# A new step schedule for the last differential-attention head, with its probability transposes moved to the block path

A Trainium2 kernel in raw Bass, reviewed for correctness before it was run.

## The reference

~~~python
import math
import jax, jax.numpy as jnp
from jax import lax
import numpy as np
D_MODEL = 2048
BATCH = 1
SEQ = 128
DEPTH = 1
DEC_BATCH = 1
DEC_SEQ = 512
PAST_LEN = 256
GRID_W = 64
Q_BLOCK = 128
ROPE_THETA = 10000.0
EPS = 1e-6
H_A = 8
DK_A = 64
DV_A = 2 * DK_A
H_B = 8
KV_B = 2
DH_B = 128
G_B = H_B // KV_B
A_Q = H_A * 2 * DK_A
A_K = H_A * 2 * DK_A
A_V = H_A * DV_A
A_G = H_A * DV_A
B_Q = H_B * DH_B
B_K = KV_B * DH_B
B_V = KV_B * DH_B
B_G = H_B * DH_B
D_IN = A_Q + A_K + A_V + A_G + B_Q + B_K + B_V + B_G
D_MIX = A_V + B_Q
SPLIT_POINTS = [int(s) for s in np.cumsum([A_Q, A_K, A_V, A_G, B_Q, B_K, B_V])]
kernel_name = "hymba_diff_gqa_diffusion_step"
def rms_norm(x, g):
    xf = x.astype(jnp.float32)
    y = xf * lax.rsqrt(jnp.mean(xf * xf, axis=-1, keepdims=True) + EPS)
    return (y * g.astype(jnp.float32)).astype(x.dtype)
def adaln(cond, w_ada_l, b_ada_l):
    mod = jax.nn.silu(cond) @ w_ada_l + b_ada_l
    return jnp.split(mod, 3, axis=-1)
def axial_rope(n_tok, rot_dim):
    n_rows = n_tok // GRID_W
    rows = jnp.repeat(jnp.arange(n_rows, dtype=jnp.float32), GRID_W)
    cols = jnp.tile(jnp.arange(GRID_W, dtype=jnp.float32), n_rows)
    quarter = rot_dim // 4
    inv_freq = 1.0 / (ROPE_THETA ** (jnp.arange(quarter, dtype=jnp.float32) / quarter))
    ang = jnp.concatenate([rows[:, None] * inv_freq, cols[:, None] * inv_freq], axis=-1)
    return jnp.cos(ang), jnp.sin(ang)
def apply_rope(x, cos, sin):
    shape = (1, cos.shape[0]) + (1,) * (x.ndim - 3) + (cos.shape[1],)
    cos = cos.reshape(shape)
    sin = sin.reshape(shape)
    xf = x.astype(jnp.float32)
    x1, x2 = jnp.split(xf, 2, axis=-1)
    out = jnp.concatenate([x1 * cos - x2 * sin, x1 * sin + x2 * cos], axis=-1)
    return out.astype(x.dtype)
def sweep_query_blocks(attend, q):
    b, lq = q.shape[:2]
    nb = lq // Q_BLOCK
    qb = jnp.moveaxis(q.reshape((b, nb, Q_BLOCK) + q.shape[2:]), 1, 0)
    out = lax.map(attend, qb)
    out = jnp.moveaxis(out, 0, 1)
    return out.reshape((b, lq) + out.shape[3:])
def diff_attention(q, k, v, lam):
    scale = 1.0 / math.sqrt(DK_A)
    def attend(qb):
        s = jnp.einsum('bqhcd,bshcd->bhcqs', qb, k).astype(jnp.float32) * scale
        p = jax.nn.softmax(s, axis=-1)
        p = p[:, :, 0] - lam[None, :, None, None] * p[:, :, 1]
        return jnp.einsum('bhqs,bshe->bqhe', p.astype(v.dtype), v)
    return sweep_query_blocks(attend, q)
def gqa_attention(q, k, v):
    b, lq = q.shape[:2]
    q = q.reshape(b, lq, KV_B, G_B, DH_B)
    scale = 1.0 / math.sqrt(DH_B)
    def attend(qb):
        s = jnp.einsum('bqkgd,bskd->bkgqs', qb, k).astype(jnp.float32) * scale
        p = jax.nn.softmax(s, axis=-1)
        return jnp.einsum('bkgqs,bskd->bqkgd', p.astype(v.dtype), v)
    out = sweep_query_blocks(attend, q)
    return out.reshape(b, lq, H_B, DH_B)
def mixer_inputs(h, w_in_l, q_norm_l, k_norm_l):
    b, n = h.shape[:2]
    z = h @ w_in_l
    qa, ka, va, ga, qb, kb, vb, gb = jnp.split(z, SPLIT_POINTS, axis=-1)
    qa = qa.reshape(b, n, H_A, 2, DK_A)
    ka = ka.reshape(b, n, H_A, 2, DK_A)
    va = va.reshape(b, n, H_A, DV_A)
    qb = rms_norm(qb.reshape(b, n, H_B, DH_B), q_norm_l)
    kb = rms_norm(kb.reshape(b, n, KV_B, DH_B), k_norm_l)
    vb = vb.reshape(b, n, KV_B, DH_B)
    return qa, ka, va, ga, qb, kb, vb, gb
def mixer_outputs(oa, ob, ga, gb, subln_l, lam_init, w_out_l):
    b, n = oa.shape[:2]
    oa = rms_norm(oa, subln_l) * (1.0 - lam_init)
    o = jnp.concatenate([oa.reshape(b, n, A_V) * jax.nn.silu(ga),
                         ob.reshape(b, n, B_Q) * jax.nn.silu(gb)], axis=-1)
    return o @ w_out_l
def diff_lambda(lq1, lk1, lq2, lk2, lam_init):
    f = jnp.float32
    return (jnp.exp(jnp.sum(lq1.astype(f) * lk1.astype(f), axis=-1))
            - jnp.exp(jnp.sum(lq2.astype(f) * lk2.astype(f), axis=-1)) + lam_init)
def setup_inputs(seed: int = 0) -> dict:
    key = jax.random.key(seed)
    ks = jax.random.split(key, 24)
    f = jnp.float32
    nrm = lambda k, s: jax.random.normal(k, s, f)
    d = D_MODEL
    return {
        "x_prompt": nrm(ks[0], (BATCH, SEQ, d)),
        "x_sample": nrm(ks[1], (DEC_BATCH, DEC_SEQ, d)),
        "cache_diff_k": nrm(ks[2], (DEC_BATCH, DEPTH, PAST_LEN, H_A, 2 * DK_A)),
        "cache_diff_v": nrm(ks[3], (DEC_BATCH, DEPTH, PAST_LEN, H_A, DV_A)),
        "cache_gqa_k": nrm(ks[4], (DEC_BATCH, DEPTH, PAST_LEN, KV_B, DH_B)),
        "cache_gqa_v": nrm(ks[5], (DEC_BATCH, DEPTH, PAST_LEN, KV_B, DH_B)),
        "c": nrm(ks[6], (DEC_BATCH, d)),
        "c_ctx": nrm(ks[7], (d,)),
        "w_ada": nrm(ks[8], (DEPTH, d, 3 * d)) * (0.5 * d ** -0.5),
        "b_ada": nrm(ks[9], (DEPTH, 3 * d)) * 0.02,
        "g_norm": 1.0 + 0.05 * nrm(ks[10], (DEPTH, d)),
        "w_in": nrm(ks[11], (DEPTH, d, D_IN)) * d ** -0.5,
        "lam_q1": nrm(ks[12], (DEPTH, H_A, DK_A)) * 0.1,
        "lam_k1": nrm(ks[13], (DEPTH, H_A, DK_A)) * 0.1,
        "lam_q2": nrm(ks[14], (DEPTH, H_A, DK_A)) * 0.1,
        "lam_k2": nrm(ks[15], (DEPTH, H_A, DK_A)) * 0.1,
        "subln_g": 1.0 + 0.05 * nrm(ks[16], (DEPTH, DV_A)),
        "q_norm_g": 1.0 + 0.05 * nrm(ks[17], (DEPTH, DH_B)),
        "k_norm_g": 1.0 + 0.05 * nrm(ks[18], (DEPTH, DH_B)),
        "w_out": nrm(ks[19], (DEPTH, D_MIX, d)) * D_MIX ** -0.5,
        "g_final": 1.0 + 0.05 * nrm(ks[20], (d,)),
    }
def reference(x_prompt, x_sample, cache_diff_k, cache_diff_v, cache_gqa_k, cache_gqa_v,
              c, c_ctx, w_ada, b_ada, g_norm, w_in, lam_q1, lam_k1, lam_q2, lam_k2,
              subln_g, q_norm_g, k_norm_g, w_out, g_final):
    xp = x_prompt
    xs = x_sample
    bp, n_ctx = xp.shape[:2]
    bs, n_lat = xs.shape[:2]
    n_past = cache_diff_k.shape[2]
    cos_a, sin_a = axial_rope(n_lat, DK_A)
    cos_b, sin_b = axial_rope(n_lat, DH_B)
    st_dk, st_dv, st_gk, st_gv = [], [], [], []
    for l in range(DEPTH):
        lam_init = 0.8 - 0.6 * math.exp(-0.3 * l)
        lam = diff_lambda(lam_q1[l], lam_k1[l], lam_q2[l], lam_k2[l], lam_init)
        shift, scale, gate = adaln(c_ctx[None, None, :], w_ada[l], b_ada[l])
        h = rms_norm(xp, g_norm[l]) * (1.0 + scale) + shift
        qa, ka, va, ga, qb, kb, vb, gb = mixer_inputs(h, w_in[l], q_norm_g[l], k_norm_g[l])
        oa = diff_attention(qa, ka, va, lam)
        ob = gqa_attention(qb, kb, vb)
        xp = xp + gate * mixer_outputs(oa, ob, ga, gb, subln_g[l], lam_init, w_out[l])
        st_dk.append(ka.reshape(bp, n_ctx, H_A, 2 * DK_A))
        st_dv.append(va)
        st_gk.append(kb)
        st_gv.append(vb)
        shift, scale, gate = adaln(c[:, None, :], w_ada[l], b_ada[l])
        h = rms_norm(xs, g_norm[l]) * (1.0 + scale) + shift
        qa, ka, va, ga, qb, kb, vb, gb = mixer_inputs(h, w_in[l], q_norm_g[l], k_norm_g[l])
        qa = apply_rope(qa, cos_a, sin_a)
        ka = apply_rope(ka, cos_a, sin_a)
        qb = apply_rope(qb, cos_b, sin_b)
        kb = apply_rope(kb, cos_b, sin_b)
        ka_all = jnp.concatenate([ka, cache_diff_k[:, l].reshape(bs, n_past, H_A, 2, DK_A)], axis=1)
        va_all = jnp.concatenate([va, cache_diff_v[:, l]], axis=1)
        kb_all = jnp.concatenate([kb, cache_gqa_k[:, l]], axis=1)
        vb_all = jnp.concatenate([vb, cache_gqa_v[:, l]], axis=1)
        oa = diff_attention(qa, ka_all, va_all, lam)
        ob = gqa_attention(qb, kb_all, vb_all)
        xs = xs + gate * mixer_outputs(oa, ob, ga, gb, subln_g[l], lam_init, w_out[l])
    y_prompt = rms_norm(xp, g_final)
    y_sample = rms_norm(xs, g_final)
    new_diff_k = jnp.stack(st_dk, axis=1)
    new_diff_v = jnp.stack(st_dv, axis=1)
    new_gqa_k = jnp.stack(st_gk, axis=1)
    new_gqa_v = jnp.stack(st_gv, axis=1)
    return (y_prompt, y_sample, new_diff_k, new_diff_v, new_gqa_k, new_gqa_v)
_drawn_inputs = setup_inputs
def setup_inputs(seed=0):
    import zlib
    import numpy as np
    out = dict(_drawn_inputs(seed))
    spreads = {}
    factors = {'cache_diff_k': 2.778,
     'cache_gqa_k': 8.0,
     'cache_gqa_v': 8.0,
     'lam_q1': 6.767,
     'lam_k1': 6.133,
     'lam_q2': 8.0,
     'lam_k2': 8.0,
     'subln_g': 8.0,
     'q_norm_g': 8.0}
    for name, (base, spread) in spreads.items():
        noise = np.random.default_rng([zlib.crc32(name.encode()), seed]).standard_normal(out[name].shape)
        drawn = base * np.exp(spread * noise) if base else spread * noise
        out[name] = __import__('jax').numpy.asarray(drawn.astype(out[name].dtype))
    for name, factor in factors.items():
        out[name] = (out[name] * factor).astype(out[name].dtype)
    return out
~~~

## The kernel before

This version passed the check below.

Parts that the change does not touch are left out, as marked.

~~~python
import math
from contextlib import ExitStack
import numpy as np
import concourse.bass as bass
from concourse import mybir
F32 = mybir.dt.float32
F32R = mybir.dt.float32r
ALU = mybir.AluOpType
ACT = mybir.ActivationFunctionType
AX_X = mybir.AxisListType.X
P = 128
D_MODEL = 2048
KT = D_MODEL // P
TILES = 5
LAT = 4
PAST = 2
NKEY = (LAT + PAST) * P
H_A, DK_A = 8, 64
H_B, KV_B, DH = 8, 2, 128
NCOL = 512
LAM_INIT = 0.8 - 0.6 * math.exp(0.0)
EPS = 1e-6
GRID_W = 64
A_COLS = 4 * H_A * DH
QB0 = A_COLS
KB0 = QB0 + H_B * DH
GB0 = KB0 + 2 * KV_B * DH
KV_IT = 0
G_IT = 1
D_IT = G_IT + H_B // 2
OUT_IT = D_IT + H_A
OUTS = D_MODEL // NCOL
Y_LEFT = D_MODEL // 2
Y_COLS = NCOL // 2
ITS = OUT_IT + OUTS
RING = 3
W_RING = 4
W_AHEAD = 3
W_LAST = W_RING + 2
RAW_RING = 2
ADA_RING = 6
GATE_EARLY = [9, 11, 13, 15]
GATE_LATE = [1, 2, 3, 4, 5, 7, 8, 9]
ADA_TILES = [2, 2, 4, 4, 4]
BLOCKS = len(ADA_TILES)
ADA_FIRST = [sum(ADA_TILES[:c]) for c in range(BLOCKS)]
ADA_LOADS = [2 * n for n in ADA_TILES]
ADA_LOAD0 = [sum(ADA_LOADS[:c]) for c in range(BLOCKS)]
HT_GROUPS = 4
FILL_COLS = 16
KV_QK_STEP = 13
SPLIT_K = 8
RANGES = [(0, 2), (2, 4), (4, SPLIT_K), (SPLIT_K, KT)]
SEGMENTS = [(it, k0, k1) for k0, k1 in RANGES for it in (KV_IT, G_IT)]
SEGMENTS += [(it, 0, KT) for it in range(G_IT + 1, ITS)]
PARTS = len(SEGMENTS) - ITS
COPIED, ADDED, LAST_ADDED = (0, 1), (2, 3, 4, 5), (6, 7)
ORDER = [(it, s) for it, k0, k1 in SEGMENTS for s in range(k0, k1)]
SEG_OF = [g for g, (it, k0, k1) in enumerate(SEGMENTS) for s in range(k0, k1)]
EARLY_PAIRS = (SPLIT_K + KT) // 2
OPEN = 4
FIRST_TILES, LATER_TILES = (0, 1, 2), (3, 4)
OPEN_UNITS = [(q, t) for tiles in (FIRST_TILES, LATER_TILES) for q in range(OPEN) for t in tiles]
OPEN_Z = [(SEG_OF[q], t) for q, t in OPEN_UNITS if q % 2]
def seg_start(q):
    return q == 0 or SEG_OF[q] != SEG_OF[q - 1]
def seg_end(q):
    return q == len(ORDER) - 1 or SEG_OF[q] != SEG_OF[q + 1]
def z_count(g, t):
    return OPEN_Z.index((g, t)) + 1 if g < 2 else TILES * g + t + 1
def chore_step(it, s):
    return s - SPLIT_K if it == G_IT else s
def z_turn(it, t):
    return TILES * (it + PARTS) + t + 1
MIX = list(range(H_A, H_A + H_B)) + list(range(H_A))
ROW_LAG = 3
N_SPILL = KT - 2
STEPS = {
    1: [("O", -1)], 3: [("QK", 0)], 4: [("S", 0)], 5: [("S", 1)], 6: [("T", 0)], 7: [("S", 2), ("V", 0)],
    8: [("T", 1)], 9: [("S", 3), ("V", 1)], 10: [("T", 2)], 11: [("S", 4), ("V", 2)], 12: [("T", 3)],
    13: [("V", 3)], 14: [("T", 4)], 15: [("V", 4)],
}
STEPS_D = {s: work for s, work in STEPS.items() if s != 3}
STEPS_D[2] = [("QK", 0)]
LAST_STEPS = dict(STEPS_D)
LAST_STEPS[10] = [("T", 2), ("S", 4)]
LAST_STEPS[11] = [("V", 2), ("T", 3)]
LAST_STEPS[12] = [("V", 3), ("T", 4)]
LAST_STEPS[13] = [("V", 4)]
LAST_STEPS[14] = [("O", 0)]
LAST_STEPS[15] = []
LAST_PLACES = {11: [1, 3, 4], 12: [2, 3, 4], 13: [2], 14: [2, 3]}
QUAD, KB, SUB = 4, LAT + PAST, P // 4
def by_blocks(a, t):
    return t > 0 and group_kind(a) == "D" and a < OUT_IT - 1
def group_kind(a):
    return "KV" if a == KV_IT else "G" if a < D_IT else "D"
def heads(a):
    return 2 if group_kind(a) == "G" else 1
def steps_at(it, s):
    out = []
    if it > OUT_IT:
        return out
    if it == KV_IT + 1:
        return [("QK", KV_IT, 0)] if s == KV_QK_STEP else []
    for kind, t in (LAST_STEPS if it == OUT_IT else STEPS_D if group_kind(it - 1) == "D" else STEPS).get(s, []):
        a = it - 1
        if kind == "O":
            a, t = a + t, 0
        if not 0 <= a < OUT_IT or (group_kind(a) == "KV" and kind != "QK"):
            continue
        if kind == "O" and group_kind(a) == "G":
            continue
        out.append((kind, a, t))
        if kind == "V" and group_kind(a) == "G":
            out.append(("GT", a, t))
    return out
def banks_of(kind, a, t):
    g = group_kind(a)
    if kind == "QK":
        return 4 if g == "KV" else 3
    if kind == "S":
        return (3 if g == "D" else 4) if t else 2
    if kind == "T":
        return 0 if by_blocks(a, t) else (2 if t else 1) * (2 if g == "G" and t else 1)
    if kind == "O":
        return 2
    return 1
def parts_of(kind, a, t):
    if kind == "S" and group_kind(a) == "D":
        return 1
    return banks_of(kind, a, t)
def v_first(steps):
    return [kind for kind, *_ in steps][:2] == ["V", "T"]
def pieces_at(it, s):
    flat = [(*step, part) for step in steps_at(it, s) for part in range(parts_of(*step))]
    out = [[] for _ in range(TILES)]
    if it == OUT_IT and s in LAST_PLACES:
        for piece, place in zip(flat, LAST_PLACES[s]):
            out[place].append(piece)
        return out
    for i, piece in enumerate(flat):
        if len(flat) > TILES:
            out[i * TILES // len(flat)].append(piece)
        elif piece[0] in ("V", "GT"):
            out[TILES - 1 if s < KT - 1 else 1 + i].append(piece)
        else:
            out[i].append(piece)
    return out
def gate_unit(cc, k):
    return (cc - 1) * (KT // 4) + k // 4
GATE_PLACES = {1: [(1, s) for s in GATE_LATE], 2: [(1, 12), (1, 13)] + [(2, s) for s in GATE_LATE[:6]],
               3: [(2, 10), (2, 11), (2, 12), (2, 13)] + [(3, s) for s in GATE_LATE[:4]]}
GATE_LOAD_AT = {1: [(1, 0), (1, 0), (1, 3), (1, 5)], 2: [(1, 8), (1, 10), (1, 14), (2, 3)],
                3: [(2, 5), (2, 8), (2, 12), (2, 14)]}
GATE_OUT = {1: 10, 2: 9, 3: 6}
GATE_SUMS, GATE_SUM_AT, GATE_ROWS_AT, GATE_OUT_AT, GATE_LOADS = {}, {}, {}, {}, {}
for _k in range(KT):
    _it, _s = G_IT + 1 + _k // len(GATE_EARLY), GATE_EARLY[_k % len(GATE_EARLY)]
    GATE_SUMS[(_it, _s)] = (0, [_k])
    if _k + 1 < KT:
        GATE_LOADS[divmod(KT * _it + _s + 1, KT)] = [(0, _k + 1)]
GATE_LOADS[(G_IT + 1, 1)] = [(0, 0)]
GATE_SUM_AT[(D_IT + 1, 0)] = GATE_ROWS_AT[(D_IT + 1, 0)] = GATE_OUT_AT[(D_IT + 1, 3)] = 0
for _cc in range(1, OUTS):
    _it = OUT_IT + _cc
    for _i, (_p, _s) in enumerate(GATE_PLACES[_cc]):
        GATE_SUMS[(OUT_IT + _p, _s)] = (_cc, [2 * _i, 2 * _i + 1])
    for _q, (_p, _s) in enumerate(GATE_LOAD_AT[_cc]):
        GATE_LOADS.setdefault((OUT_IT + _p, _s), []).append((_cc, _q))
    GATE_SUM_AT[(_it, GATE_OUT[_cc])] = GATE_ROWS_AT[(_it, GATE_OUT[_cc])] = GATE_OUT_AT[(_it, GATE_OUT[_cc] + 1)] = _cc
ADA_SLOTS = {2: [20, 22, 25, 29, 32, 35], 3: [38 + 4 * e for e in range(8)], 4: [70 + 3 * e for e in range(8)]}
OPEN_ADA = {5: [(1, 0)], 9: [(1, 1)], 11: [(1, 2)], 15: [(2, 0)], 18: [(2, 1)]}
OPEN_HT_ADA = {2: (1, 3)}
OPEN_COLS = 13
ADA_PIECES, MOD_AT = {}, {}
for _c, _slots in ADA_SLOTS.items():
    for _e, _i in enumerate(_slots):
        ADA_PIECES.setdefault(_i, []).append(("ADA", _c, _e + ADA_LOADS[_c] - len(_slots)))
    ADA_PIECES.setdefault(_slots[-1] + (1 if _c == 2 else 2), []).append(("COLS", _c, 0))
    MOD_AT[_slots[-1] // TILES] = _c
H_AT, _q = {}, 0
for _k in range(ADA_FIRST[2], KT):
    _c = max(c for c in range(BLOCKS) if ADA_FIRST[c] <= _k)
    _q = max([_q + 1] + [q for q, c in MOD_AT.items() if c == _c])
    H_AT[_q] = _k
def count_turns():
    first, place, used = {}, [], [0] * (RING + TILES)
    def take(key, banks):
        first[key] = len(place)
        for b in banks:
            place.append((b, used[b]))
            used[b] += 1
    take("VEC", [2])
    def block(c):
        take(("ADA", c), [c % 2])
        take(("COLS", c), [c % 2])
    for i in range(len(FIRST_TILES) * HT_GROUPS):
        take(("HT", i), [RING + i % TILES])
    for i, (g, t) in enumerate((g, t) for g in range(HT_GROUPS) for t in LATER_TILES):
        take(("HT", HT_GROUPS * t + g), [(RING + 3, RING + 4, 2)[i % 3]])
    for c in range(BLOCKS):
        block(c)
    b = 0
    for it in range(ITS):
        for s in range(KT):
            if (it, s) in GATE_SUM_AT:
                take(("GATE", GATE_SUM_AT[(it, s)]), [0])
            for step in steps_at(it, s):
                if step[0] == "QK":
                    b = 0
                n = banks_of(*step)
                if step[:2] == ("QK", KV_IT):
                    take(step, [1, 2, 0, 1])
                    continue
                take(step, [(b + i) % RING for i in range(n)])
                b = (b + n) % RING
    return first, place
TURN, PLACE = count_turns()
HT_USES = [sum(PLACE[TURN[("HT", i)]][0] == RING + t for i in range(TILES * HT_GROUPS)) for t in range(TILES)]
def build(nc, x_prompt, x_sample, cache_diff_k, cache_diff_v, cache_gqa_k, cache_gqa_v, c, c_ctx, w_ada,
          b_ada, g_norm, w_in, lam_q1, lam_k1, lam_q2, lam_k2, subln_g, q_norm_g, k_norm_g, w_out, g_final,
          ropes_a, ropes_b, y_prompt, y_sample, new_dk, new_dv, new_gk, new_gv):
    w_in2 = w_in[0]
    w_out2 = w_out[0]
    w_ada2 = w_ada[0]
    wa_v = w_in2[:, 0:A_COLS].rearrange("(k p) (s h c) -> h p k s c", p=P, s=4, h=H_A)
    w_v = w_in2.rearrange("(k p) n -> p k n", p=P)
    wo_v = w_out2.rearrange("(k p) n -> p k n", p=P)
    ada_v = w_ada2.rearrange("(k p) n -> k p n", p=P)
    ada_p = w_ada2.rearrange("(k p) n -> p k n", p=P)
    xs_v = x_sample[0].rearrange("(t p) d -> p t d", p=P)
    dk_v = cache_diff_k[0, 0].rearrange("(j p) h d -> p j h d", p=P)
    dv_v = cache_diff_v[0, 0].rearrange("(j p) h d -> p j h d", p=P)
    gk_v = cache_gqa_k[0, 0].rearrange("(j p) h d -> p j h d", p=P)
    gv_v = cache_gqa_v[0, 0].rearrange("(j p) h d -> p j h d", p=P)
    o_spill = nc.dram_tensor("o_spill", (H_A + H_B, P, TILES * P), F32).ap()
    gate_rows = nc.dram_tensor("gate_rows", (2, D_MODEL), F32).ap()
    p_spill = nc.dram_tensor("p_spill", (2, P, NKEY), F32).ap()
    at = [(nc.sbuf_base + 31) // 32 * 32]
    def region(nbytes):
        start = at[0]
        at[0] += (nbytes + 31) // 32 * 32
        assert at[0] <= nc.sbuf_usable_end, (at[0], nc.sbuf_usable_end)
        return start
    def place(name, shape, dt, start):
        size = 4 * int(np.prod(shape[1:]))
        return nc.alloc_sbuf_tensor_at(name, list(shape), dt, offset=start), start + size
    def new(name, shape, dt=F32):
        return place(name, shape, dt, region(4 * int(np.prod(shape[1:]))))[0]
    x0 = region(4 * KT * TILES * P)
    xt_hi, _ = place("xt_hi", [P, KT, TILES * P], F32R, x0)
    x_junk, _ = place("x_junk", [P, D_MODEL], F32, x0 + 4 * (KT * TILES * P - D_MODEL))
    x0 = region(4 * KT * TILES * P)
    xt_lo, _ = place("xt_lo", [P, KT, TILES * P], F32R, x0)
    xn_t, _ = place("xn_t", [P, KT, TILES * P], F32, x0)
    w_hi = new("w_hi", [P, W_RING, NCOL], F32R)
    w_lo = new("w_lo", [P, W_RING, NCOL], F32R)
    w_raw = new("w_raw", [P, RAW_RING, 2, NCOL])
    r1 = region(4 * 12800)
    ada_raw, e = place("ada_raw", [P, ADA_RING, 2 * D_MODEL // 2], F32, r1)
    vec_rows, e = place("vec_rows", [96, P], F32, e)
    cs_t, e = place("cs_t", [P, 32], F32, e)
    assert e <= r1 + 4 * 12800
    e = r1
    q_hi, q_lo, k_hi, k_lo, v_hl = ([] for _ in range(5))
    for i in range(2):
        attn = (("q_hi", q_hi, [P, TILES * P]), ("q_lo", q_lo, [P, TILES * P]), ("k_hi", k_hi, [P, NKEY + P]),
                ("k_lo", k_lo, [P, NKEY + P]), ("v_hl", v_hl, [P, 7, 2 * DH]))
        for name, tiles, shape in attn:
            tile, e = place(f"{name}{i}", shape, F32R, e)
            tiles.append(tile)
        if i == 0:
            pt0 = e
            pt, e = place("pt", [P, 2, 2, NKEY], F32R, e)
            pt_hi, pt_lo = ([pt[:, c, u, :] for c in range(2)] for u in range(2))
    assert e <= r1 + 4 * 12800
    pt_f, _ = place("pt_f", [P, NKEY], F32, pt0)
    p_blocks = [place(f"p_blocks{i}", [P, QUAD, KB * SUB], F32, pt0 + 4 * NKEY * (1 + i))[0] for i in range(2)]
    v_f, _ = place("v_f", [P, 7, DH], F32, pt0 - 4 * 7 * 2 * DH)
    lam_raw = [place(f"lam_raw{i}", [P, 2, H_A * DK_A], F32, start)[0] for i, start in enumerate((r1, pt0))]
    y_sb, e = place("y_sb", [P, TILES, D_MODEL], F32, r1)
    gf_b, e = place("gf_b", [P, D_MODEL], F32, e)
    r2 = region(4 * TILES * D_MODEL)
    x_sb, e = place("x_sb", [P, TILES, D_MODEL], F32, r2)
    zs, e = place("zs", [P, TILES, NCOL], F32, r2)
    x_add, _ = place("x_add", [P, TILES, NCOL], F32, r2)
    kv_raw, e = place("kv_raw", [P, 2, 2, 2 * DH], F32, e)
    s0 = e
    s_sb, e = place("s_sb", [P, 2, 2, NKEY], F32, e)
    rope_t, _ = place("rope_t", [P, 4, LAT * NCOL // 4], F32, s0)
    part_g, _ = place("part_g", [P, TILES, NCOL], F32, s0)
    rope_k, e0 = place("rope_k", [P, 4, LAT * NCOL // 4], F32, e)
    sq_k, e0 = place("sq_k", [P, TILES, 2 * DH], F32, e0)
    sg, e = place("sg", [P, TILES, 2 * DH], F32, e)
# ... lines 296 to 326 left out
    with ExitStack() as ctx:
        z_ps = ctx.enter_context(nc.psum_tensor("z_ps", [P, TILES, NCOL], F32))
        ring = [ctx.enter_context(nc.psum_tensor(f"ring{b}", [P, 512], F32)) for b in range(RING)]
        banks = ring + [z_ps[:, t, :] for t in range(TILES)]
        def sem(name):
            return ctx.enter_context(nc.semaphore(name))
# ... lines 333 to 406 left out
        N_VH = [1 if group_kind(a) == "D" else 2 if group_kind(a) == "KV" else 0 for a in range(OUT_IT)]
        def qk_parts(a):
            n = TURN[("QK", a, 0)]
            g = group_kind(a)
            S, C = LAT * P, PAST * P
# ... lines 412 to 421 left out
        LOW, HIGH = slice(0, DK_A), slice(DK_A, P)
        HALVES = (LOW, HIGH)
        def qk_halves(a):
            n = TURN[("QK", a, 0)]
            S, C = LAT * P, PAST * P
            return [("q", n, 0, S, 0), ("k", n + 1, 0, S, 0), ("k", n + 2, 0, C + P, S), ("q", n + 2, C + P, P, S)]
        QKP = [8 if group_kind(a) == "D" else len(qk_parts(a)) for a in range(OUT_IT)]
# ... lines 429 to 442 left out
        PT_BEFORE = {}
# ... lines 444 to 450 left out
        V_DONE, OG_DONE, G_DONE, ROW_DONE = [], [], [], []
# ... lines 452 to 462 left out
        STATE_DONE = [32 * (1 + max(0, a - D_IT + 1)) for a in range(OUT_IT)]
        KV_LOADED = [32 * (1 + max(0, a - D_IT + 1)) for a in range(OUT_IT)]
        SPILLS = [N_SPILL - H_B // 2, H_B // 2]
        def before(table, a):
            return table[a - 1] if a else 0
        def zs_free(eng, it):
# ... lines 469 to 471 left out
            eng.wait_ge(state_out, STATE_DONE[it - 1])
            wait_free(eng, TURN[("QK", it - 1, 0)] + banks_of("QK", it - 1, 0) - 1)
        def wait_outputs(eng, a, t):
            if group_kind(a) == "G":
# ... lines 476 to 583 left out
        def _(pe):
# ... lines 585 to 667 left out
            def step_qk(a, part):
                n = TURN[("QK", a, 0)] + part
                g = group_kind(a)
                if part == 0:
# ... lines 672 to 708 left out
            def step_s(a, t, part):
                n = TURN[("S", a, t)] + part
                if t == 0 and part == 0:
                    for u in range(3):
                        wait_free(pe, TURN[("QK", a, 0)] + u)
                if group_kind(a) == "D":
                    if t == 0:
# ... lines 716 to 824 left out
            for q, (it, s) in list(enumerate(ORDER[:-W_LAST]))[OPEN:]:
                pieces = pieces_at(it, s)
                def between(t):
                    input_pieces(q, t)
                    for kind, a, tile, part in pieces[t]:
                        if kind == "QK":
                            step_qk(a, part)
                        elif kind == "S":
# ... lines 833 to 852 left out
        def _(act):
# ... lines 854 to 1099 left out
            for q, (it, s) in list(enumerate(ORDER))[OPEN:]:
# ... lines 1101 to 1127 left out
                for kind, a, t in late:
                    if kind == "QK":
                        qk_his(a)
                    elif kind == "S":
# ... lines 1132 to 1168 left out
        def _(dve):
# ... lines 1170 to 1497 left out
            for q, (it, s) in list(enumerate(ORDER))[OPEN:]:
# ... lines 1499 to 1558 left out
                for kind, a, t in late:
                    if kind == "QK":
                        qk_los(a)
                    elif kind == "S":
# ... lines 1563 to 1601 left out
        def _(pool):
# ... lines 1603 to 1627 left out
            def load_kv(a):
# ... lines 1629 to 1631 left out
                if a:
                    prev = KV_IT if a == D_IT else a - 1
                    pool.wait_ge(v_lo_done, V_DONE[prev])
                    n = TURN[("QK", prev, 0)]
                    for u in range(banks_of("QK", prev, 0)):
                        wait_free(pool, n + u)
                    pool.wait_ge(kv_in, KV_LOADED[prev])
# ... lines 1639 to 1695 left out
            def load_out_operands(cc):
                if cc:
                    pool.wait_ge(y_add, TILES * cc)
                else:
                    pool.wait_ge(state_out, STATE_DONE[OUT_IT - 1])
                    pool.wait_ge(o_lo_done, N_SPILL)
                    pool.wait_ge(g_ready, G_DONE[OUT_IT - 1])
                    wait_free(pool, TURN[("QK", OUT_IT - 1, 0)] + 2)
                cols = slice(NCOL * cc, NCOL * (cc + 1))
                pool.dma_start(x_add[:, 0, :], x_prompt[0, :, cols]).then_inc(x_add_in, 16)
# ... lines 1706 to 1818 left out
_INS = ["x_prompt", "x_sample", "cache_diff_k", "cache_diff_v", "cache_gqa_k", "cache_gqa_v", "c", "c_ctx", "w_ada",
        "b_ada", "g_norm", "w_in", "lam_q1", "lam_k1", "lam_q2", "lam_k2", "subln_g", "q_norm_g", "k_norm_g",
        "w_out", "g_final"]
_OUTS = [(1, P, D_MODEL), (1, LAT * P, D_MODEL), (1, 1, P, H_A, DH), (1, 1, P, H_A, DH), (1, 1, P, KV_B, DH),
# ... lines 1823 to 1833 left out
def kernel(**inputs):
# ... lines 1835 to 1842 left out
    for name, a in arrays.items():
        args.append(nc.dram_tensor(name, a.shape, mybir.dt.from_np(a.dtype), kind="ExternalInput").ap())
    for i, shape in enumerate(_OUTS):
        args.append(nc.dram_tensor(f"out_{i}_dram", shape, F32, kind="ExternalOutput").ap())
# ... lines 1847 to 1850 left out
~~~

## The change

The last differential head runs beside the first output projection block, and its chain of scores, transposes and value products decides when the remaining output work can start. The change starts that chain one step earlier and spreads scores, transposes and value products over steps 3 to 13. It also lets the last head's latent tiles use the `by_blocks` transpose that the other differential heads use, so those transposes take no PSUM banks or TensorE pieces. `LAST_PLACES` is cut down to match.

~~~diff
--- before.py
+++ after.py
@@ -81,19 +81,17 @@
     13: [("V", 3)], 14: [("T", 4)], 15: [("V", 4)],
 }
 STEPS_D = {s: work for s, work in STEPS.items() if s != 3}
 STEPS_D[2] = [("QK", 0)]
-LAST_STEPS = dict(STEPS_D)
-LAST_STEPS[10] = [("T", 2), ("S", 4)]
-LAST_STEPS[11] = [("V", 2), ("T", 3)]
-LAST_STEPS[12] = [("V", 3), ("T", 4)]
-LAST_STEPS[13] = [("V", 4)]
-LAST_STEPS[14] = [("O", 0)]
-LAST_STEPS[15] = []
-LAST_PLACES = {11: [1, 3, 4], 12: [2, 3, 4], 13: [2], 14: [2, 3]}
+LAST_STEPS = {
+    1: [("O", -1)], 2: [("QK", 0)], 3: [("S", 0)], 4: [("S", 1)], 5: [("T", 0)], 6: [("V", 0), ("S", 2)], 7: [("T", 1)],
+    8: [("V", 1), ("S", 3)], 9: [("T", 2), ("S", 4)], 10: [("V", 2)], 11: [("T", 3)], 12: [("V", 3), ("T", 4)], 13: [("V", 4)],
+    14: [("O", 0)], 15: [],
+}
+LAST_PLACES = {12: [2], 13: [4], 14: [2, 3]}
 QUAD, KB, SUB = 4, LAT + PAST, P // 4
 def by_blocks(a, t):
-    return t > 0 and group_kind(a) == "D" and a < OUT_IT - 1
+    return t > 0 and group_kind(a) == "D"
 def group_kind(a):
     return "KV" if a == KV_IT else "G" if a < D_IT else "D"
 def heads(a):
     return 2 if group_kind(a) == "G" else 1
~~~

## The check

The check is the build for the chip, then a run in the instruction-level simulator with its race detector on. The run must end, and the outputs must be finite and agree with the reference within bounds. The ways it can end:

A. it passes
B. a data race: two accesses to the same memory (SBUF, PSUM or DRAM) that nothing orders, a PSUM bank conflict among them
C. a semaphore race: a wait that different increments can meet, or an increment or clear that is not ordered with a wait and can change what the wait sees
D. deadlock or hang: instructions wait on each other for ever, whether the build finds the cycle, the simulator stops, or the run times out
E. NaN or inf turns up in an output or on the way
F. wrong values: finite, but they differ from the reference by more than the check allows
G. a read of memory that was never written or still holds another tile's data, or an access out of bounds
H. the build refuses the kernel: no space, an operand or instruction that the hardware rules do not allow, or a check of the builder such as low-precision accumulation
I. the chip stops the program with an error

## The review, before the run

**PSUM ring order against TensorE order (least trusted).**
Two functions must agree. `count_turns` gives out ring banks in the order of the list from `steps_at`. `pieces_at` decides where TensorE emits each piece among the five tile places of a step. A piece may use a bank only after the bank's earlier turn is released, so emission order must follow list order wherever two pieces share a bank.

In the old schedule it did. `7: [("S", 2), ("V", 0)]` puts S at place 0 and V at place 4. The old V-first steps 11 and 12 had explicit rising places, `[1, 3, 4]` and `[2, 3, 4]`.

The new table has `6: [("V", 0), ("S", 2)]` and `8: [("V", 1), ("S", 3)]`, and `LAST_PLACES` has no entry for 6 or 8. The general rule therefore applies. `flat` is `[V0, S2]`, because a D-head S is one part.
- V0 takes `out[TILES - 1 if s < KT - 1 else 1 + i]`, which is place 4.
- S2 takes `out[i]` with i = 1, which is place 1.
- TensorE thus emits S2 before V0, while the turns say V0 before S2.

Bank trace for `it == OUT_IT`, with `b = 0` at QK:

| Step | Banks | Next b |
|---|---|---|
| QK | 0, 1, 2 | 0 |
| S0 | 0, 1 | 2 |
| S1 | 2, 0, 1 | 2 |
| T0 | 2 | 0 |
| V0 | 0 | 1 |
| S2 | 1, 2, 0 | 1 |
| V1 | 1 | 2 |
| S3 | 2, 0, 1 | 2 |

Number bank 0's uses from QK: QK is u, S0 is u+1, S1 is u+2, V0 is u+3 and S2's third bank is u+4. S2 needs V0's output evacuated from bank 0. V0's matmuls stand three places later in TensorE's own stream, behind that wait. ScalarE and VectorE cannot release a product that was never made.

An S of three banks takes the whole ring, so the overlap with V is certain. The Trainium skill's TensorE page says matmuls keep program order; only weight loads are pulled ahead. V0 cannot overtake S2. V1 and S3 repeat the pattern on bank 1 at step 8.

The exact claim wait is in omitted lines. `PLACE` stores `(b, used[b])`, a per-bank use count, so any wait built from it has this dependency.

**Other changed places.**
- `LAST_PLACES` lengths: step 12 has V3 only, because a block T has zero banks and parts, and gets `[2]`. Step 13 has V4 and gets `[4]`. Step 14 has two O parts and gets `[2, 3]`. `zip` drops nothing.
- Step 9, `[("T", 2), ("S", 4)]`: T2 has no parts and S4 sits at place 0. Safe.
- Steps 3 to 5 hold one entry each, so place and turn order agree. `step_s` still waits for all three QK banks at t = 0.
- Two-deep `s_sb`: S4 would reuse the slot of S2, whose T2 is listed earlier in step 9. Plausible.
- Block path for the last head: `p_blocks` and `p_spill` have two slots each and now serve four more tiles. `y_sb` later overlays the same region. The spill counts and the reuse waits are in omitted lines, so this is a secondary race or count risk. T1 comes at step 7, after the step 6 stall.
- `v_first` tests only for `["V", "T"]`, so it gives `["V", "S"]` no special treatment. It does not alter `pieces_at`.
- Shapes and SBUF sizes are unchanged, so a build refusal would need a hidden assertion. The arithmetic of a block T is the one other heads already use.

The program should stop at `it == OUT_IT`, step 6, with TensorE waiting on bank 0 and the other engines waiting on TensorE.

Chances: A 6, B 4, C 2, D 83, E 1, F 2, G 1, H 1, I 0.
Forecast: D

## The result

The version deadlocked.

~~~text
DeadlockException: Deadlock detected!
simulate(): machine quiescent with 48 timeline(s) still parked — deadlock:
  core 0 I-10001: parked on SemWait { wait: SyncWait { sync_type: semaphore, id: 138, ant_name: Some("bank_full2"), wait_mode: sem_ge_imm, wait_value: Some(128), wait_reg: None }, receive_overhead_ns: 8 }
  core 0 I-10003: parked on DeviceAcquire { device: Engine { engine: Activation, component: WAIT_STAGE }, role: OTHER, parts: DeviceParts { mask: 65535, mode: 0 } }
  core 0 I-10004: parked on DeviceAcquire { device: Engine { engine: Activation, component: WAIT_STAGE }, role: OTHER, parts: DeviceParts { mask: 65535, mode: 0 } }
  core 0 I-10006: parked on DeviceAcquire { device: Engine { engine: Activation, component: WAIT_STAGE }, role: OTHER, parts: DeviceParts { mask: 65535, mode: 0 } }
  core 0 I-12522: parked on SemWait { wait: SyncWait { sync_type: semaphore, id: 146, ant_name: Some("bank_free2"), wait_mode: sem_ge_imm, wait_value: Some(128), wait_reg: None }, receive_overhead_ns: 11 }
  core 0 I-13730: parked on SemWait { wait: SyncWait { sync_type: semaphore, id: 166, ant_name: Some("g_inv"), wait_mode: sem_ge_imm, wait_value: Some(59), wait_reg: None }, receive_overhead_ns: 35 }
  core 0 I-13732: parked on DeviceAcquire { device: Engine { engine: Pool, component: WAIT_STAGE }, role: OTHER, parts: DeviceParts { mask: 65535, mode: 0 } }
  core 0 I-13734: parked on DeviceAcquire { device: Engine { engine: Pool, component: WAIT_STAGE }, role: OTHER, parts: DeviceParts { mask: 65535, mode: 0 } }
  core 0 I-13736: parked on DeviceAcquire { device: Engine { engine: Pool, component: WAIT_STAGE }, role: OTHER, parts: DeviceParts { mask: 65535, mode: 0 } }
  core 0 I-13738: parked on DeviceAcquire { device: Engine { engine: Pool, component: WAIT_STAGE }, role: OTHER, parts: DeviceParts { mask: 65535, mode: 0 } }
  core 0 I-13740: parked on DeviceAcquire { device: Engine { engine: Pool, component: WAIT_STAGE }, role: OTHER, parts: DeviceParts { mask: 65535, mode: 0 } }
  core 0 I-13742: parked on DeviceAcquire { device: Engine { engine: Pool, component: WAIT_STAGE }, role: OTHER, parts: DeviceParts { mask: 65535, mode: 0 } }
  core 0 I-13744: parked on DeviceAcquire { device: Engine { engine: Pool, component: WAIT_STAGE }, role: OTHER, parts: DeviceParts { mask: 65535, mode: 0 } }
  core 0 I-13746: parked on DeviceAcquire { device: Engine { engine: Pool, component: WAIT_STAGE }, role: OTHER, parts: DeviceParts { mask: 65535, mode: 0 } }
[cut]
~~~

## The repair

A later version passed the same check. Against the failing version:

~~~diff
--- before.py
+++ after.py
@@ -77,20 +77,20 @@
 N_SPILL = KT - 2
 STEPS = {
     1: [("O", -1)], 3: [("QK", 0)], 4: [("S", 0)], 5: [("S", 1)], 6: [("T", 0)], 7: [("S", 2), ("V", 0)],
     8: [("T", 1)], 9: [("S", 3), ("V", 1)], 10: [("T", 2)], 11: [("S", 4), ("V", 2)], 12: [("T", 3)],
     13: [("V", 3)], 14: [("T", 4)], 15: [("V", 4)],
 }
 STEPS_D = {s: work for s, work in STEPS.items() if s != 3}
 STEPS_D[2] = [("QK", 0)]
 LAST_STEPS = {
-    1: [("O", -1)], 2: [("QK", 0)], 3: [("S", 0)], 4: [("S", 1)], 5: [("T", 0)], 6: [("V", 0), ("S", 2)], 7: [("T", 1)],
-    8: [("V", 1), ("S", 3)], 9: [("T", 2), ("S", 4)], 10: [("V", 2)], 11: [("T", 3)], 12: [("V", 3), ("T", 4)], 13: [("V", 4)],
+    1: [("O", -1)], 2: [("QK", 0)], 3: [("S", 0)], 4: [("S", 1)], 5: [("T", 0)], 6: [("S", 2), ("V", 0)], 7: [("T", 1)],
+    8: [("S", 3), ("V", 1)], 9: [("T", 2), ("S", 4)], 10: [("V", 2)], 11: [("T", 3)], 12: [("V", 3), ("T", 4)], 13: [("V", 4)],
     14: [("O", 0)], 15: [],
 }
 LAST_PLACES = {12: [2], 13: [4], 14: [2, 3]}
 QUAD, KB, SUB = 4, LAT + PAST, P // 4
 def by_blocks(a, t):
     return t > 0 and group_kind(a) == "D"
 def group_kind(a):
     return "KV" if a == KV_IT else "G" if a < D_IT else "D"
 def heads(a):
~~~

## Why

**The fault.** Ring banks are numbered by `count_turns`, which walks the list from `steps_at`. TensorE's emission order is set by `pieces_at`. The new table lists V before S in two steps:

`6: [("V", 0), ("S", 2)]` and `8: [("V", 1), ("S", 3)]`

`LAST_PLACES` has no entry for 6 or 8, so the general rule applies. A V goes to `out[TILES - 1 ...]`, which is place 4. The S, second in the list, goes to `out[i]`, which is place 1. The turns therefore say V0 then S2, while TensorE issues S2 then V0.

**The banks.** For the last head, QK resets `b` to 0 and takes banks 0, 1, 2. The banks after it are:
- S0: 0, 1
- S1: 2, 0, 1
- T0: 2
- V0: 0
- S2: 1, 2, 0

S2's use of bank 0 is numbered one after V0's. In TensorE's code order the waiter, S2, stands first. V0, which must fill bank 0 and have it drained before S2 may have it, stands behind. Nobody can drain a V0 that was never issued, so TensorE waits on work behind itself.

**The tool's numbers.** Bank 2's uses can be counted from the printed tables:
- VEC takes 1, the later HT turns take 2, and the KV QK takes 1. That makes 4.
- Each of the 4 GQA groups takes 16 (QK 1, S1 2, S2 1, V0 1, T1 1, S3 2, T2 2, S4 1, GT2 1, T3 1, GT3 1, T4 1, GT4 1). That makes 68.
- Each of the 7 earlier differential heads takes 8 (QK, S1, T0, S2, S3, S4, V2, O). That makes 124.
- In the last head, QK, S1 and T0 are uses 125, 126 and 127. S2 is use 128.

With one increment per use, `bank_full2` at 128 means "S2 has filled bank 2". It never did, so the stop is at step 6, before step 8 was reached. The instructions parked on the Activation wait stage suggest that I-10001 is ScalarE's wait for those scores. `bank_free2` at 128 (I-12522) fits a wait for S2's bank 2 to be released. It is hardly S3's claim of the next use, because TensorE had not got past S2. `g_inv` at 59 fits a Pool wait further down the chain.

**The repair.** It swaps the two lists to `[("S", 2), ("V", 0)]` and `[("S", 3), ("V", 1)]` and changes nothing else. S then sits at place 0 and V at place 4, in the same order as the turns. After T0, S2 takes banks 0, 1, 2 and V0 takes bank 0 after it. S3 takes 1, 2, 0 and V1 takes bank 1 after it. The order is made consistent, so this is a cure.

The step 8 swap is needed by the same argument: V1 takes bank 1 before S3's 2, 0, 1. A version with only step 6 swapped was not run.

**What had nothing to do with it.** The wider `by_blocks`, the earlier start, the cut `LAST_PLACES`, and steps 9 to 15 are all unchanged in the version that passed.

**Not settled.** The report is cut and shows no line that is plainly TensorE's. Its wait on bank 0 is derived from the code. Bank 2 also stayed unfilled. The claim code is left out. Which engine drains V0 is not shown either.

## On a chip

Yes. A semaphore that only TensorE's own later matmul can lead to would never be met, so the run would hang and end in a timeout. This rests on the printed code's order and on the Trainium skill's "TensorE: Matmul & The Clock Gate", by which matmuls keep program order and only weight loads are pulled ahead; a chip run was not made.

## The review in hindsight

The review named the cause and the letter. The deciding step was to run `pieces_at` by hand on `[V0, S2]`, giving places 4 and 1, and to set that against the bank numbers from `count_turns`. Bank 0 then had V0 at u+3 and S2 at u+4 with the emission reversed. It also found the second instance at step 8, which the repair swaps too.

It predicted a stop at step 6 "with TensorE waiting on bank 0 and the other engines waiting on TensorE". Counting bank 2's uses puts the printed `bank_full2` value of 128 on S2, which agrees. The TensorE line itself is not in the part of the report shown.

The block-path transposes were held as a secondary risk because their waits are left out. The passing version keeps them, so that suspicion is closed.

## What to carry to other kernels

Where one table numbers buffer turns and another function decides the emission order, recompute both orders after any edit to the schedule and compare them wherever two pieces share a bank. An in-order engine that claims a buffer's turn n+1 before it has issued that buffer's turn n waits on itself, and no other engine can free it. Swapping two entries in a step list can change the turn order even when the emitted places look harmless. To place a semaphore value from a deadlock report, count that bank's uses through the schedule until the number is reached, provided each use increments the semaphore once.
